# A change to a kernel

A Trainium2 kernel in raw Bass. Each change is traced through the code before it is run; then its result is given, and at the end why.

## The inputs

From the reference program:

~~~python
D_MODEL = 1024
BATCH = 1
SEQ = 2048
DEPTH = 2
DEC_BATCH = 1
DEC_SEQ = 64
PAST_LEN = 2048
CHUNK = 64
HEAD_DIM = 64
QBLK = 128
BRANCH_W = D_MODEL // 2
H_A = BRANCH_W // HEAD_DIM
A_BACK_CHUNKS = 8
A_WINDOW = A_BACK_CHUNKS * CHUNK
A_REL_CLIP = 128
H_B = BRANCH_W // HEAD_DIM
FORGET_BIAS_INIT = 4.0
H_C = BRANCH_W // HEAD_DIM
KV_C = max(1, H_C // 4)
C_WINDOW = 128
C_BACK_CHUNKS = C_WINDOW // CHUNK
H_D = BRANCH_W // HEAD_DIM
H_IDX = 4
D_IDX = 64
TOPK_MAX = 256
NUM_BUCKETS = 32
T5_MAX_DISTANCE = 128
NORM_EPS = 1e-6
NEG_INF = -1e30
N_AB = DEPTH - DEPTH // 2
N_CD = DEPTH // 2
D_A = H_A * HEAD_DIM
D_B = H_B * HEAD_DIM
D_C = H_C * HEAD_DIM
D_D = H_D * HEAD_DIM
D_MIX = D_A + D_B
AB_SIZES = (D_A, D_A, D_A, D_A, D_B, D_B, D_B, D_B, H_B)
CD_SIZES = (D_C, KV_C * HEAD_DIM, KV_C * HEAD_DIM, D_C, D_D, HEAD_DIM, HEAD_DIM, H_IDX * D_IDX, D_IDX, H_IDX, D_D)
P_AB = sum(AB_SIZES)
P_CD = sum(CD_SIZES)
kernel_name = 'hybrid_chunk_stream_encoder_step'
~~~

The reference program's inputs, by name, type and shape:

~~~text
x_prompt: float32 [1, 2048, 1024]
x_sample: float32 [1, 64, 1024]
cache_a_k: float32 [1, 1, 512, 8, 64]
cache_a_v: float32 [1, 1, 512, 8, 64]
cache_b_k: float32 [1, 1, 2048, 8, 64]
cache_b_v: float32 [1, 1, 2048, 8, 64]
cache_b_logf: float32 [1, 1, 2048, 8]
cache_c_k: float32 [1, 1, 128, 2, 64]
cache_c_v: float32 [1, 1, 128, 2, 64]
cache_d_k: float32 [1, 1, 2048, 64]
cache_d_v: float32 [1, 1, 2048, 64]
cache_d_idx: float32 [1, 1, 2048, 64]
norm_g: float32 [2, 1024]
w_in_ab: float32 [1, 1024, 4104]
b_forget: float32 [1, 8]
a_rel_table: float32 [1, 257, 8]
w_out_ab: float32 [1, 1024, 1024]
w_in_cd: float32 [1, 1024, 2756]
sinks_c: float32 [1, 8]
w_out_cd: float32 [1, 1024, 1024]
t5_table: float32 [32, 16]
final_g: float32 [1024]
~~~

## The kernel

This version passes the check below. Parts that the changes do not touch are left out, as marked.

~~~python
import numpy as np
import concourse.bass as bass
from concourse import mybir
from contextlib import ExitStack
F32 = mybir.dt.float32
BF16 = mybir.dt.bfloat16
F32R = mybir.dt.float32r
I32 = mybir.dt.int32
ALU = mybir.AluOpType
ACT = mybir.ActivationFunctionType
AX = mybir.AxisListType
P = 128
D = 1024
KT = D // P
SEQ = 2048
NB = SEQ // P + 1
LAST = NB - 1
ROWS = NB * P
HD = 64
PAIR = 2 * HD
HALF = D // 2
BANK = 512
CHUNK_TILES = BANK // P
TOPK = 256
NIDX = 4
RC = -(-ROWS // BANK)
TUNITS = HALF // P * RC
VW_W = 2 * HD + HD + NIDX
KC_U, KD_U, QI_U = 0, RC, 2 * RC
QG2_UNITS = 2 * TUNITS + 2 * NB
# ... lines 31 to 35 left out
SEL_BLOCKS = [*range(FIRST_SEL + 1, NB - N_SIGN + 1), FIRST_SEL, *range(NB - N_SIGN + 1, NB)]
NSEL = len(SEL_BLOCKS)
# ... lines 38 to 51 left out
def allocate(nc, stack, prefix):
# ... lines 53 to 57 left out
    def sb(name, shape, dt=F32):
        return stack.enter_context(nc.sbuf_tensor(f"{prefix}_{name}", shape, dt))
    def ps(name, shape=(P, BANK), dt=F32):
        return stack.enter_context(nc.psum_tensor(f"{prefix}_{name}", list(shape), dt))
    def sem(name):
        sems.append(nc.alloc_semaphore(f"{prefix}_{name}"))
        return sems[-1]
    return sb, ps, sem
class BiasTiles:
    def __init__(self, nc, d, sb, ps, sem):
        self.nc, self.d = nc, d
        H = self.H = 8
        LA, LT = 768, 384
# ... lines 71 to 79 stand in the diff
        self.mask = sb("mask", [P, 5 * P])
        self.bank = [ps(f"bank{k}") for k in range(4)]
        self.loaded, self.lines, self.rel, self.stored, self.flipped, self.kept, self.out = (sem(n) for n in (
            "b_loaded", "b_lines", "b_relative", "b_stored", "b_flipped", "b_kept", "b_out"))
        self.backs = [sem(f"b_back_in{k}") for k in range(3)]
        self.pieces = [(k, h, c, min(w, c + BANK)) for k, w in enumerate(widths) for h in range(H)
                       for c in range(0, w, BANK)]
        self.ends = [max(n for n, x in enumerate(self.pieces) if x[0] == k) + 1 for k in range(3)]
    def load(self, sp):
        d = self.d
        sp.dma_start(self.rev[:], d.a_rev).then_inc(self.loaded, 16)
        sp.dma_start(self.t5[:], d.t5_t).then_inc(self.loaded, 16)
        sp.dma_start(self.mask[:], d.mask_a).then_inc(self.loaded, 16)
        sp.dma_start(self.flip[:], d.flip).then_inc(self.loaded, 16)
# ... lines 94 to 103 stand in the diff
                sp.dma_start(self.tile[k][:, h, :],
                             bass.AP(line.tensor, (first + h) * length, [[1, P], [1, self.widths[k]]])
                             ).then_inc(self.backs[k], 16)
        for k, dst in enumerate((d.bias_a, d.bias_c, d.bias_d)):
            sp.wait_ge(self.kept, self.ends[k])
            sp.dma_start(dst.rearrange("h p n -> p h n"), self.tile[k][:]).then_inc(self.out, 16)
        sp.wait_ge(self.out, 48)
    def reverse(self, pe, n):
        k, h, c0, c1 = self.pieces[n]
        if n == 0:
            pe.wait_ge(self.loaded, 64)
        if n == 0 or self.pieces[n - 1][0] != k:
            pe.wait_ge(self.backs[k], 16 * self.H)
        if n >= 4:
            pe.wait_ge(self.kept, n - 3)
        self.nc.tensor.matmul(self.bank[n % 4][:, 0:c1 - c0], self.flip[:], self.tile[k][:, h, c0:c1],
                              start=True, stop=True).then_inc(self.flipped, 1)
    def draw(self, dve):
        nc, H, line_t, t5 = self.nc, self.H, self.line_t, self.t5
        dve.wait_ge(self.loaded, 64)
        nc.vector.tensor_copy(self.line_a[:, 0:512], self.rev[:, 0:1].broadcast_to([H, 512])).then_inc(self.lines, 1)
        nc.vector.tensor_copy(self.line_a[:, 512:768], self.rev[:, 1:257]).then_inc(self.lines, 1)
        for lo, hi, bucket in self.d.t5_runs:
# ... lines 127 to 133 stand in the diff
        dst, src = self.tile[k][:, h, c0:c1], self.bank[n % 4][:, 0:c1 - c0]
        by_tile = lambda ap: ap.rearrange("p (t c) -> p t c", c=P)
        if k == 0:
            self.nc.vector.tensor_tensor(dst, src, self.mask[:, c0:c1], ALU.add).then_inc(self.kept, 1)
        elif k == 1:
            self.nc.vector.tensor_tensor(by_tile(dst), by_tile(src), by_tile(self.mask[:])[:, 0:5:4, :], ALU.add
                                         ).then_inc(self.kept, 1)
        else:
            self.nc.vector.tensor_copy(dst, src).then_inc(self.kept, 1)
# ... lines 143 to 151 stand in the diff
        var = sb("var", [P, NB])
        expo = sb("expo", [P, 1])
        rstd = sb("rstd", [P, NB])
        g = sb("g", [P, KT])
        ident = sb("ident", [P, P])
        pT = [ps(f"pT{k}") for k in range(4)]
        consts, squared, varied, rooted, scaled, fixed, turned, kept, rounded, split = (sem(n) for n in (
            "consts", "squared", "varied", "rooted", "scaled", "fixed", "turned", "kept", "rounded", "split"))
        xin = [sem(f"xin{k}") for k in range(NX)]
        G = KT // CHUNK_TILES
        FIRST, EACH = 8, 4
        pieces_behind = lambda b: range(min((b - FIRST) * EACH, len(tiles.pieces)) if b >= FIRST else 0,
                                        min((b - FIRST + 1) * EACH, len(tiles.pieces)) if b >= FIRST else 0)
        assert pieces_behind(NB - 1).stop == len(tiles.pieces)
        with nc.Block() as block:
            @block.sync
            def _(sp):
                tiles.load(sp)
                sp.dma_start(g[:], d.g1).then_inc(consts, 16)
                sp.dma_start(ident[:], d.ident).then_inc(consts, 16)
                tiles.move(sp)
            @block.scalar
            def _(act):
                def load(b):
                    if b >= NX:
                        act.wait_ge(turned, (b - NX + 1) * G)
                    act.dma_start(x[b % NX][:], d.x[b * P:(b + 1) * P, :]).then_inc(xin[b % NX], 16)
                for b in range(NX):
                    load(b)
                def square(b):
                    act.wait_ge(xin[b % NX], 16 * (b // NX + 1))
                    if b >= 1:
# ... lines 184 to 207 stand in the diff
                for b in range(NB):
                    pe.wait_ge(scaled, b + 1)
                    for q in range(G):
                        u = b * G + q
                        if u >= 4:
                            pe.wait_ge(kept, u - 3)
                        for k in range(CHUNK_TILES):
                            f = (q * CHUNK_TILES + k) * P
                            last = nc.tensor.transpose(pT[u % 4][:, k * P:(k + 1) * P], x[b % NX][:, f:f + P], ident[:])
                        last.then_inc(turned, 1)
                    for n in pieces_behind(b):
                        tiles.reverse(pe, n)
            @block.vector
            def _(dve):
                def variance(b):
# ... lines 223 to 233 stand in the diff
                for b in range(NB):
                    if b + 1 < NB:
                        variance(b + 1)
                    if b >= 2:
                        dve.wait_ge(split, b - 1)
                    for q in range(G):
                        u = b * G + q
                        dve.wait_ge(turned, u + 1)
                        ks = slice(q * CHUNK_TILES, (q + 1) * CHUNK_TILES)
                        nc.vector.tensor_tensor(h[b % 2][:, ks, :],
# ... lines 244 to 254 stand in the diff
    return [(0, b) for b in range(NB)]
def project(nc, sems, hT, W, pA, stage, passes, groups, w_view, dests):
    w_in, w_free, mm, ev, stored, passed_sp = sems
    units = [(j, n, c, r) for j, (kind, _) in enumerate(groups) for n, (c, r) in enumerate(group_units(kind))]
    NU = len(units)
    ring = Ring(NU, len(pA))
    turns = len(groups) // 2
    def load(sp):
        with sp.Fori(0, passes) as i:
            for j, (kind, w) in enumerate(groups):
                sp.wait_ge(w_free[j % 2], i * turns + j // 2 + 1)
                sp.sem_inc(passed_sp, 1)
                sp.dma_start(W[j % 2][:, :, 0:w], w_view(i, j)).then_inc(w_in[j % 2], 16)
    def multiply(pe):
        for k in range(2):
            pe.sem_inc(w_free[k], 1)
        with pe.Fori(0, passes) as i:
            for u, (j, n, c, r) in enumerate(units):
# ... lines 273 to 276 left out
                pe.wait_ge(ev[s], ring.before(i, u) + 1)
                for k in range(KT):
                    if kind == "T":
                        w = min(BANK, ROWS - r * BANK)
                        last = nc.tensor.matmul(pA[s][:, 0:w], W[j % 2][:, k, c * P:(c + 1) * P],
                                                hT[:, k, r * BANK:r * BANK + w], start=(k == 0), stop=(k == KT - 1))
                    else:
                        last = nc.tensor.matmul(pA[s][:, 0:w], hT[:, k, r * P:(r + 1) * P],
# ... lines 285 to 289 left out
    def evacuate(eng, mine, scalar):
        for s in mine:
            eng.sem_inc(ev[s], 1)
        if scalar:
            for s in range(2):
                eng.sem_inc(stored[s], 16)
        with eng.Fori(0, passes) as i:
            for u, (j, n, c, r) in enumerate(units):
                w = BANK if groups[j][0] == "T" else groups[j][1]
                s = ring.slot(u)
                if s in mine:
                    eng.wait_ge(mm, i * NU + u + 1)
                    eng.wait_ge(stored[s], ring.before(i, u) * 16 + 16)
                    if scalar:
                        nc.scalar.activation(stage[s][:, 0:w], pA[s][:, 0:w], ACT.Copy).then_inc(ev[s], 1)
                    else:
                        nc.vector.tensor_copy(stage[s][:, 0:w], pA[s][:, 0:w]).then_inc(ev[s], 1)
                if scalar:
                    eng.wait_ge(ev[s], ring.through(i, u) + 1)
                    eng.dma_start(dests[j](i, n), stage[s][:, 0:w]).then_inc(stored[s], 16)
        if scalar:
            for s in range(2):
                eng.wait_ge(stored[s], passes * ring.per_pass[s] * 16 + 16)
    return load, multiply, evacuate
def project_semaphores(sem, banks=2):
    return ([sem(f"w_in{j}") for j in range(2)], [sem(f"w_free{j}") for j in range(2)],
            sem("products"), [sem(f"staged{s}") for s in range(banks)], [sem(f"stored{s}") for s in range(2)],
            sem("passed_sp"))
def project_ab(nc, d, h_hi, h_lo):
    GW = BANK // 2
    PASSES, GROUPS = 2, 4 * HALF // GW
    with ExitStack() as st:
        sb, ps, sem = allocate(nc, st, "ab")
# ... lines 323 to 325 left out
        stage = [sb(f"stage{s}", [P, BANK]) for s in range(2)]
# ... lines 327 to 333 left out
        pA = [ps(f"pA{s}") for s in range(2)]
# ... lines 335 to 337 left out
        raw_in, rounded, split, mm, passed_sp, passed_dve = (sem(n) for n in (
# ... lines 339 to 341 left out
        ev = [sem(f"staged{s}") for s in range(2)]
        stored = [sem(f"stored{s}") for s in range(2)]
        chunks = [(c, min(BANK, ROWS - c)) for c in range(0, ROWS, BANK)]
        units = []
        for j in range(GROUPS):
            mine = [(c, r) for c in range(GW // P) for r in range(RC)] if j < GROUPS // 2 else [(0, b) for b in range(NB)]
# ... lines 348 to 352 left out
        def dest(i, j, n):
            kind, half = j // 2, j % 2
            if kind < 2:
                return (d.q1, d.k1)[kind][bass.ds(i, 1), half * (GW // P * RC) + n].rearrange("g p c -> (g p) c")
# ... lines 357 to 365 left out
        def round_group(act, i, j):
            act.wait_ge(raw_in, i * (GROUPS * 16) + j * 16 + 16)
            act.wait_ge(w_free[j % 2], i * turns + j // 2 + 1)
            nc.scalar.activation(W_hi[j % 2][:], raw[:], ACT.Copy).then_inc(rounded, 1)
        def split_group(dve, i, j):
            dve.wait_ge(raw_in, i * (GROUPS * 16) + j * 16 + 16)
            dve.wait_ge(rounded, i * GROUPS + j + 1)
            nc.vector.tensor_tensor(W_lo[j % 2][:], raw[:], W_hi[j % 2][:].bitcast(F32), ALU.subtract).then_inc(split, 1)
        def evacuate(eng, mine, scalar, prepare):
            for s in mine:
                eng.sem_inc(ev[s], 1)
            if scalar:
                for s in range(2):
                    eng.sem_inc(stored[s], 16)
            prepare(eng, 0, 0)
            with eng.Fori(0, PASSES) as i:
                for u, (j, n, c, r) in enumerate(units):
                    w = BANK if j < GROUPS // 2 else GW
                    s = ring.slot(u)
                    if s in mine:
                        eng.wait_ge(mm, i * NU + u + 1)
                        eng.wait_ge(stored[s], ring.before(i, u) * 16 + 16)
                        if scalar:
                            nc.scalar.activation(stage[s][:, 0:w], pA[s][:, 0:w], ACT.Copy).then_inc(ev[s], 1)
                        else:
                            nc.vector.tensor_copy(stage[s][:, 0:w], pA[s][:, 0:w]).then_inc(ev[s], 1)
                    if scalar:
                        eng.wait_ge(ev[s], ring.through(i, u) + 1)
                        eng.dma_start(dest(i, j, n), stage[s][:, 0:w]).then_inc(stored[s], 16)
                    if n == PREFETCH:
                        prepare(eng, i + (j + 1) // GROUPS, (j + 1) % GROUPS)
            if scalar:
                for s in range(2):
                    eng.wait_ge(stored[s], PASSES * ring.per_pass[s] * 16 + 16)
        with nc.Block() as block:
            @block.sync
            def _(sp):
# ... lines 403 to 405 left out
                def load(at, i, j):
                    if not isinstance(at, int) or at > 0:
                        sp.wait_ge(split, at)
                        sp.sem_inc(passed_sp, 1)
                    src = d.w_ab[bass.ds(i * GROUPS + j, 1)].rearrange("g (k p) c -> p (g k) c", p=P)
                    sp.dma_start(raw[:], src).then_inc(raw_in, 16)
                load(0, 0, 0)
                load(1, 0, 1)
# ... lines 414 to 418 left out
                for j in range(2, GROUPS):
                    load(j, 0, j)
                with sp.Fori(1, PASSES) as i:
                    for j in range(GROUPS):
                        load(i * GROUPS + j, i, j)
                load(PASSES * GROUPS, 0, 0)
                sp.wait_ge(fst, 48)
            @block.gpsimd
            def _(pool):
                pool.wait_ge(fst, 48)
                pool.wait_ge(fsum, 2)
                for x, line in enumerate((az, seq_s)):
# ... lines 431 to 434 left out
                    nc.gpsimd.tensor_tensor(line[:], line[:], z[:], ALU.subtract).then_inc(nf_split, 1)
# ... lines 436 to 440 left out
            def _(pe):
# ... lines 442 to 444 left out
                for n, (c, w) in enumerate(chunks):
                    if n >= 2:
                        pe.wait_ge(fz, n - 1)
                    products(pF[n % 2][0:8, 0:w], lambda k: (wf_hi[:, k, :], wf_lo[:, k, :]),
                             lambda k: (h_hi[:, k, c:c + w], h_lo[:, k, c:c + w])).then_inc(fmm, 1)
                with pe.Fori(0, PASSES) as i:
                    for u, (j, n, c, r) in enumerate(units):
                        s = ring.slot(u)
                        if n == 0:
                            pe.wait_ge(split, i * GROUPS + j + 1)
                        pe.wait_ge(ev[s], ring.before(i, u) + 1)
                        if j < GROUPS // 2:
                            w = min(BANK, ROWS - r * BANK)
                            cols, rows = slice(c * P, (c + 1) * P), slice(r * BANK, r * BANK + w)
                            last = products(pA[s][:, 0:w], lambda k: (W_hi[j % 2][:, k, cols], W_lo[j % 2][:, k, cols]),
                                            lambda k: (h_hi[:, k, rows], h_lo[:, k, rows]))
                        else:
                            rows = slice(r * P, (r + 1) * P)
                            last = products(pA[s][:, 0:GW], lambda k: (h_hi[:, k, rows], h_lo[:, k, rows]),
# ... lines 464 to 469 left out
            def _(act):
                act.wait_ge(small, 48)
                nc.scalar.activation(wf_hi[:], wf[:], ACT.Copy).then_inc(wf_split, 1)
                round_group(act, 0, 0)
                act.wait_ge(chain, 1)
                nc.scalar.activation(az[:], az[:], ACT.Exp, scale=-1.0).then_inc(exped, 1)
# ... lines 476 to 479 left out
            def _(dve):
# ... lines 481 to 483 left out
                nc.vector.tensor_tensor(wf_lo[:], wf[:], wf_hi[:].bitcast(F32), ALU.subtract).then_inc(wf_split, 1)
# ... lines 485 to 489 left out
                nc.vector.scalar_tensor_tensor(az[:], z[:], -1.0, z[:], ALU.mult, ALU.max).then_inc(chain, 1)
                dve.wait_ge(lned, 1)
                nc.vector.scalar_tensor_tensor(z[:], z[:], 0.0, az[:], ALU.min, ALU.subtract).then_inc(gated, 1)
                dve.wait_ge(gated, 1)
                nc.vector.tensor_copy(seq_s[:, SEQ:ROWS], z[:, SEQ:ROWS]).then_inc(chain, 1)
                nc.vector.tensor_tensor_scan(az[:], zero[:].broadcast_to([8, ROWS]), z[:], 0.0,
                                             ALU.add, ALU.subtract).then_inc(fsum, 1)
                dve.wait_ge(chain, 2)
                nc.vector.tensor_tensor_scan(seq_s[:], zero[:].broadcast_to([8, ROWS]), seq_s[:], 0.0,
                                             ALU.add, ALU.subtract).then_inc(fsum, 1)
# ... lines 500 to 592 left out
def attention_by_keys(nc, d, caches, q_src, k_src, v_src, ck_src, cv_src, out_dst):
# ... lines 594 to 600 left out
    with ExitStack() as st:
        sb, ps, sem = allocate(nc, st, "attAB")
# ... lines 603 to 689 left out
        def round_item(act, h, n):
# ... lines 691 to 694 left out
            hi, w, scale = ((k_a, ROWS, 1.0), (q_a, ROWS, HD ** -0.5), (c_a, n_cache[h] * P, 1.0))[n]
            nc.scalar.activation(hi[j][:, 0:w], raw[m % 2][:, 0:w], ACT.Copy, scale=scale).then_inc(rounded, 1)
        def split_queries(dve, h):
            j, m = h % 2, ITEMS * h + 1
            dve.wait_ge(rounded, m + 1)
            nc.vector.tensor_scalar(q_b[j][0:FORGET, :], q_a[j][0:FORGET, :].bitcast(F32), only_q[0:FORGET, 0:1], None,
                                    ALU.mult).then_inc(copied, 1)
            dve.wait_ge(copied, h + 1)
            nc.vector.scalar_tensor_tensor(q_a[j][HD:P, :], raw[m % 2][HD:P, 0:ROWS], HD ** -0.5,
                                           q_a[j][HD:P, :].bitcast(F32), ALU.mult, ALU.subtract).then_inc(q_split, 1)
        def split_keys(pool, h, n):
            j, m = h % 2, ITEMS * h + n
            pool.wait_ge(rounded, m + 1)
# ... lines 708 to 721 left out
        with nc.Block() as block:
# ... lines 723 to 758 left out
            def _(pe):
# ... lines 760 to 765 left out
                def maximum(m):
# ... lines 767 to 780 left out
                    rows = slice(b * P, (b + 1) * P)
# ... lines 782 to 887 left out
            def _(act):
# ... lines 889 to 895 left out
                def keep_row(u):
# ... lines 897 to 900 left out
                    nc.scalar.activation(q_b[h % 2][SHIFT:FORGET, blocks[0] * P:blocks[0] * P + w],
                                         p_s[g % 3][SHIFT:FORGET, 0:w], ACT.Copy).then_inc(row_kept, 1)
                def keep(u):
# ... lines 904 to 907 left out
                    nc.scalar.activation(o_t[u % 2][:, 0:w], p_o[u % 2][0:VW, 0:w], ACT.Copy).then_inc(o_kept, 1)
# ... lines 909 to 922 left out
            def _(dve):
# ... lines 924 to 941 left out
                def negate(u):
# ... lines 943 to 953 left out
                    nc.vector.tensor_tensor(lo, nm[u % 2][:, 0:n, :], hi.bitcast(F32), ALU.subtract).then_inc(shifted, 1)
# ... lines 955 to 999 left out
                for tile, w in ((k_b, ROWS), (c_b, WIDEST * P)):
                    for j in pair:
                        nc.vector.tensor_scalar(tile[j][HD:AUX, :], tile[j][HD:AUX, :].bitcast(F32), shown[HD:AUX, 0:1], None,
                                                ALU.mult).then_inc(fixed, 1)
# ... lines 1004 to 1074 left out
        turns = lambda b: range(-(-self.tiles[b] // CHUNK_TILES)) if kind == "D" else range(0)
# ... lines 1076 to 1118 left out
def attention_by_blocks(nc, d, kind, q_first, key_srcs, out_dst):
# ... lines 1120 to 1127 left out
    with ExitStack() as st:
        sb, ps, sem = allocate(nc, st, "att" + kind)
# ... lines 1130 to 1232 left out
        with nc.Block() as block:
            @block.sync
            def _(sp):
                sp.dma_start(ident[:], d.ident).then_inc(consts, 16)
                sp.dma_start(bias[:], (d.bias_c if kind == "C" else d.bias_d).rearrange("h p n -> p h n")).then_inc(consts, 16)
                if kind == "C":
                    sp.dma_start(sink[:], d.sinks.broadcast_to([P, HEADS])).then_inc(consts, 16)
# ... lines 1240 to 1450 left out
            def _(act):
                def round_keys(m):
# ... lines 1453 to 1455 left out
                    nc.scalar.activation(hi[g][:], raw[m % 2][:, 0:w], ACT.Copy).then_inc(key_rounded, 1)
                def round_queries(b):
# ... lines 1458 to 1460 left out
                    nc.scalar.activation(q_a[b % NQ][:], q_raw[b % NRAW][:], ACT.Copy, scale=HD ** -0.5).then_inc(q_rounded, 1)
                def keep_mask(b, k):
# ... lines 1463 to 1468 left out
                    nc.scalar.activation(msk_t[b % 2][:, k * BANK:k * BANK + w], p_s[g % 3][:, 0:w], ACT.Copy).then_inc(mask_kept, 1)
                def keep_row(u):
# ... lines 1471 to 1473 left out
                    nc.scalar.activation(q_b[b % NQ][SHIFT:AUX, x * GROUP:(x + 1) * GROUP, :],
                                         p_s[g % 3][SHIFT:AUX, :].rearrange("p (h n) -> p h n", n=P), ACT.Copy).then_inc(row_kept, 1)
# ... lines 1476 to 1489 left out
                def keep(u):
# ... lines 1491 to 1493 left out
                    nc.scalar.activation(o_t[u % 2][:], p_o[u % 2][0:VW, :], ACT.Copy).then_inc(o_kept, 1)
# ... lines 1495 to 1521 left out
            def _(dve):
# ... lines 1523 to 1528 left out
                def split_queries(b):
                    s = b % NQ
                    dve.wait_ge(q_copied, b + 1)
                    nc.vector.scalar_tensor_tensor(q_a[s][HD:P], q_raw[b % NRAW][HD:P], HD ** -0.5, q_a[s][HD:P].bitcast(F32),
                                                   ALU.mult, ALU.subtract).then_inc(q_split, 1)
# ... lines 1534 to 1562 left out
                def negate(u):
# ... lines 1564 to 1575 left out
                    nc.vector.tensor_tensor(lo, nm[u % 2][:], hi.bitcast(F32), ALU.subtract).then_inc(shifted, 1)
# ... lines 1577 to 1594 left out
                def output(u):
# ... lines 1596 to 1608 left out
                    nc.vector.tensor_tensor(o[b % 2][:, x * GROUP * HD:(x + 1) * GROUP * HD].rearrange("p (h c) -> p h c", c=HD),
                                            view[:, :, 0:HD], rs[u % 2][:].broadcast_to([P, GROUP, HD]), ALU.mult).then_inc(o_out, 1)
# ... lines 1611 to 1653 left out
def mix_out(nc, d, tag, o_dram, gate_of, w_dram, x_dram, g_dram, hT, rows_dram):
    final = hT is None
    with ExitStack() as st:
        sb, ps, sem = allocate(nc, st, tag)
# ... lines 1658 to 1660 left out
        expo = sb("expo", [P, 1])
# ... lines 1662 to 1669 left out
        sq = [sb(f"sq{k}", [P, D]) for k in pair]
# ... lines 1671 to 1673 left out
        var = [sb(f"var{k}", [P, 1]) for k in pair]
        rstd = [sb(f"rstd{k}", [P, 1]) for k in pair]
        G = KT // CHUNK_TILES
# ... lines 1677 to 1682 left out
        (rows_in, x_in, sig, gated, mixed, m_turned, m_rounded, m_kept, multiplied, added, squared, varied, rooted, normed,
         h_turned, h_kept, stored) = ([sem(f"{n}{k}") for k in pair] for n in (
# ... lines 1685 to 1711 left out
        with nc.Block() as block:
            @block.sync
            def _(sp):
# ... lines 1715 to 1721 left out
                def load(n, s):
                    if isinstance(n, int) and n == 0 and s == 1:
                        weights()
                    rows = bass.ds((n * 2 + s) * P, P)
                    sp.wait_ge(m_turned[s], n * G)
                    sp.sem_inc(passed_sp, 1)
                    sp.dma_start(o[s][:], o_dram[rows, :]).then_inc(rows_in[s], 16)
                    sp.dma_start(gt[s][:, 0:HALF], gate_of[0][rows, :]).then_inc(rows_in[s], 16)
                    sp.dma_start(gt[s][:, HALF:D], gate_of[1][rows, :]).then_inc(rows_in[s], 16)
                def load_x(n, s):
                    rows = bass.ds((n * 2 + s) * P, P)
                    sp.wait_ge(normed[s], n)
                    sp.sem_inc(passed_sp, 1)
                    sp.wait_ge(stored[s], n * 16)
                    sp.sem_inc(passed_sp, 1)
                    sp.dma_start(x[s][:], x_dram[rows, :]).then_inc(x_in[s], 16)
                in_turn(sp, load, load_x)
            @block.scalar
            def _(act):
# ... lines 1741 to 1744 left out
                def lead(n, s):
                    if is_first(n, s):
                        sigmoid(0, 0)
                        for k in range(KT):
                            act.wait_ge(w_in[k % NRAW], 16 * (k // NRAW + 1))
                            nc.scalar.activation(W_hi[:, k, :], raw[k % NRAW][:], ACT.Copy).then_inc(w_rounded, 1)
                    act.wait_ge(multiplied[s], n)
                    for q in range(G):
                        act.wait_ge(m_turned[s], n * G + q + 1)
# ... lines 1754 to 1758 left out
                def trail(n, s):
                    act.wait_ge(added[s], n * G + G)
                    act.wait_ge(varied[s], n)
                    nc.scalar.activation(sq[s][:], x[s][:], ACT.Square, accum_out=ss[s][:]).then_inc(squared[s], 1)
                    if final:
                        act.wait_ge(stored[s], n * 16)
                    else:
                        act.dma_start(rows_dram[bass.ds((n * 2 + s) * P, P), :], x[s][:]).then_inc(stored[s], 16)
                        act.wait_ge(h_turned[s], n * G)
                    act.wait_ge(rooted[s], n + 1)
                    nc.scalar.activation(xn[s][:], x[s][:], ACT.Copy, scale=rstd[s][:]).then_inc(normed[s], 1)
                    if final:
                        act.wait_ge(h_kept[s], n + 1)
                        act.dma_start(rows_dram[bass.ds((n * 2 + s) * P, P), :], xn[s][:]).then_inc(stored[s], 16)
                in_turn(act, lead, trail)
                act.wait_ge(stored[0], (LAST // 2 + 1) * 16)
                act.wait_ge(stored[1], (LAST // 2) * 16)
            @block.gpsimd
            def _(pool):
                nc.gpsimd.memset(expo[:], -0.5).then_inc(fixed, 1)
                pool.wait_ge(fixed, 1)
                def gate(n, s):
                    pool.wait_ge(sig[s], n + 1)
                    pool.wait_ge(rows_in[s], n * 48 + 48)
                    nc.gpsimd.tensor_tensor(gt[s][:], gt[s][:], sg[s][:], ALU.mult).then_inc(gated[s], 1)
                    pool.wait_ge(gated[s], n + 1)
                    nc.gpsimd.tensor_tensor(o[s][:], o[s][:], gt[s][:], ALU.mult).then_inc(mixed[s], 1)
# ... lines 1786 to 1790 left out
                def trail(n, s):
                    pool.wait_ge(varied[s], n + 1)
                    pool.wait_ge(normed[s], n)
                    nc.gpsimd.tensor_tensor(rstd[s][:], var[s][:], expo[:], ALU.pow).then_inc(rooted[s], 1)
                in_turn(pool, lead, trail)
            @block.tensor
            def _(pe):
# ... lines 1798 to 1807 left out
                def multiply(n, s):
                    if is_first(n, s):
                        pe.wait_ge(w_split, KT)
                    pe.wait_ge(m_kept[s], n * G + G)
                    pe.wait_ge(added[s], n * G)
# ... lines 1813 to 1836 left out
            def _(dve):
# ... lines 1838 to 1842 left out
                def lead(n, s):
                    for q in range(G):
                        dve.wait_ge(m_rounded[s], n * G + q + 1)
                        ks = slice(q * CHUNK_TILES, (q + 1) * CHUNK_TILES)
                        nc.vector.tensor_tensor(m_lo[s][:, ks, :], pM[q][:].rearrange("p (k n) -> p k n", k=CHUNK_TILES),
                                                m_hi[s][:, ks, :].bitcast(F32), ALU.subtract).then_inc(m_kept[s], 1)
                def keep_normed(n, s):
                    for q in range(G):
                        dve.wait_ge(h_turned[s], n * G + q + 1)
                        ks = slice(q * CHUNK_TILES, (q + 1) * CHUNK_TILES)
                        nc.vector.tensor_tensor(hT[:, ks, bass.ds((n * 2 + s) * P, P)],
                                                pH[q][:].rearrange("p (k n) -> p k n", k=CHUNK_TILES),
                                                g[:, ks].unsqueeze(2).broadcast_to([P, CHUNK_TILES, P]),
                                                ALU.mult).then_inc(h_kept[s], 1)
                def trail(n, s):
# ... lines 1858 to 1862 left out
                    dve.wait_ge(squared[s], n + 1)
                    dve.wait_ge(rooted[s], n)
                    nc.vector.tensor_scalar(var[s][:], ss[s][:], 1.0 / D, EPS, ALU.mult, ALU.add).then_inc(varied[s], 1)
                    if final:
                        dve.wait_ge(normed[s], n + 1)
                        nc.vector.tensor_tensor(xn[s][:], xn[s][:], g[:], ALU.mult).then_inc(h_kept[s], 1)
# ... lines 1869 to 1873 left out
def project_index(nc, d, hT):
    with ExitStack() as st:
        sb, ps, sem = allocate(nc, st, "ix")
        W = [sb("W0", [P, KT, BANK]), sb("W1", [P, KT, VW_W])]
        stage = [sb(f"stage{s}", [P, BANK]) for s in range(2)]
        pA = [ps(f"pA{s}") for s in range(2)]
        sems = project_semaphores(sem)
        with nc.Block() as block:
            load, multiply, evacuate = project(
                nc, sems, hT, W, pA, stage, 1, [("T", BANK), ("N", VW_W)],
# ... lines 1884 to 1893 left out
def index_scores(nc, d, sc):
    with ExitStack() as st:
        sb, ps, sem = allocate(nc, st, "is")
# ... lines 1897 to 1922 left out
        with nc.Block() as block:
            @block.sync
            def _(sp):
# ... lines 1926 to 1932 left out
                def queries(n):
# ... lines 1934 to 1937 left out
                    for half in halves:
                        for h in range(NIDX):
                            u = QI_U + h // 2 * RC + b // CHUNK_TILES
# ... lines 1941 to 1949 left out
            def _(pe):
                pe.wait_ge(cleared, 2)
                for u, (n, h, a, w, _) in enumerate(units):
# ... lines 1953 to 1959 left out
                    ks = slice(a * P, (a + w) * P)
# ... lines 1961 to 1968 left out
            def _(act):
                def queries(n):
# ... lines 1971 to 1973 left out
                    nc.scalar.activation(q2[n % 2][:], q_raw[n % 2][:], ACT.Copy).then_inc(q_rounded, 1)
                def round_keys(m):
                    act.wait_ge(k_in, (m + 1) * 32)
                    hi, lo, w = keys[m]
                    nc.scalar.activation(hi[:], k_raw[:, 0:w], ACT.Copy).then_inc(k_rounded, 1)
# ... lines 1979 to 1991 left out
            def _(dve):
                def queries(n):
                    dve.wait_ge(q_in[n % 2], (n // 2 + 1) * 16 * 2 * NIDX)
                    dve.wait_ge(q_rounded, n + 1)
                    lo = slice(HD, PAIR)
                    nc.vector.tensor_tensor(q2[n % 2][lo], q_raw[n % 2][lo], q2[n % 2][lo].bitcast(F32), ALU.subtract
                                            ).then_inc(q_split, 1)
                def split_keys(m):
# ... lines 2000 to 2002 left out
                    nc.vector.tensor_tensor(lo[0:HD], k_raw[0:HD, 0:w], hi[0:HD].bitcast(F32), ALU.subtract
# ... lines 2004 to 2007 left out
                for u, (n, h, a, w, end) in enumerate(units):
# ... lines 2009 to 2017 left out
                    if h == 0:
                        nc.vector.tensor_scalar(dst, rl[u % 3][:, 0:w * P], weight, None, ALU.mult).then_inc(summed, 1)
                    else:
                        dve.wait_ge(summed, place[(n, h - 1, a)] + 1)
                        nc.vector.scalar_tensor_tensor(dst, rl[u % 3][:, 0:w * P], weight, dst, ALU.mult, ALU.add
# ... lines 2023 to 2027 left out
def top_k(nc, d, sc, sem, sb):
# ... lines 2029 to 2033 left out
    kept = sb("kept", [P, NSEL])
# ... lines 2035 to 2048 left out
    STEPS, TOPBIT = 32, -2 ** 31
# ... lines 2050 to 2053 left out
    def search(dve):
# ... lines 2055 to 2062 left out
        for s in range(STEPS):
            bit = STEPS - 1 - s
# ... lines 2065 to 2089 left out
    def remember(dve, s):
        if s == 0:
            nc.vector.tensor_copy(kept[:], cnt[0][:]).then_inc(remembered, 1)
        else:
            dve.wait_ge(remembered, s)
            nc.vector.copy_predicated(kept[:], pred[s % 2][:], cnt[s % 2][:]).then_inc(remembered, 1)
# ... lines 2096 to 2106 left out
    def masks(dve):
        tail = slice(NOWN, NSEL)
        done = STEPS * NOWN
        dve.wait_ge(turned, STEPS)
        remember(dve, STEPS - 1)
# ... lines 2112 to 2120 left out
        for k in range(N_SIGN):
# ... lines 2122 to 2124 left out
            nc.vector.tensor_scalar(junk[0][:, 0:w], sc[n][:], T[:, n:n + 1], -LOWEST, ALU.is_le, ALU.mult
                                    ).then_inc(fixed, 1)
            dve.wait_ge(fixed, 3 + 2 * k)
            nc.vector.tensor_tensor_reduce(out=rank[:, 0:w], in0=junk[0][:, 0:w], in1=sc[n][:], scale=1.0,
# ... lines 2129 to 2132 left out
        dve.wait_ge(remembered, STEPS)
        nc.vector.copy_predicated(T[:, tail], pred[0][:, tail], above[:]).then_inc(fixed, 1)
        nc.vector.tensor_tensor(kept[:, tail], kept[:, tail], limit[:, tail], ALU.subtract).then_inc(fixed, 1)
        dve.wait_ge(fixed, at + 2)
        nc.vector.scalar_tensor_tensor(kept[:, tail], kept[:, tail], 2.0 * TOPK - 0.5, cnt[0][:, tail],
                                       ALU.add, ALU.subtract).then_inc(fixed, 1)
        dve.wait_ge(fixed, at + 3)
        nc.vector.copy_predicated(kept[:, tail], pred[0][:, tail], cnt[0][:, tail]).then_inc(fixed, 1)
        dve.wait_ge(fixed, at + 4)
        nc.vector.tensor_scalar(left[:], kept[:], -1.0, TOPK + 0.5, ALU.mult, ALU.add).then_inc(fixed, 1)
# ... lines 2143 to 2149 left out
        for n, w in enumerate(widths):
# ... lines 2151 to 2153 left out
            nc.vector.tensor_tensor_scan(rank[:, 0:w], junk[n % 2][:, 0:w], zero[:].broadcast_to([P, w]), 0.0,
# ... lines 2155 to 2163 left out
            nc.vector.tensor_tensor(gate[:, 0:w], junk[n % 2][:, 0:w], gate[:, 0:w], ALU.mult).then_inc(chosen, 1)
# ... lines 2165 to 2167 left out
    def open_gate(act, n):
# ... lines 2169 to 2171 left out
            act.wait_ge(chosen, 2 * n)
        else:
            act.wait_ge(signed, STEPS * N_SIGN)
        nc.scalar.activation(gate[:, 0:w], rank[:, 0:w], ACT.Sign, bias=room[:, n:n + 1], scale=-1.0).then_inc(gated, 1)
    def leave(act, n):
        act.wait_ge(chosen, 2 * n + 2)
        nc.scalar.activation(out[n], more[:, 0:widths[n]], ACT.Copy, scale=-NEG, bias=NEG).then_inc(outed, 1)
    def send(sp, n):
        sp.wait_ge(outed, n + 1)
        sp.dma_start(d.select[SEL_BLOCKS[n], :, 0:widths[n]], out[n]).then_inc(sent, 16)
    return search, signs, masks, open_gate, leave, send, sent
def project_cd(nc, d, hT, sc):
    with ExitStack() as st:
# ... lines 2185 to 2191 stand in the diff
        w_view = lambda j: d.w_cd[j].rearrange("(k p) c -> p k c", p=P)
        search, signs, masks, open_gate, leave, send, sent = top_k(nc, d, sc, sem, sb)
# ... lines 2194 to 2200 stand in the diff
        while int(LEAD + u * PACE) < STEPS:
            in_step[int(LEAD + u * PACE)].append(u)
            u += 1
        for k in range(EARLY):
            in_mask[0].append(u)
            u += 1
        tiles = 0
        for n, b in enumerate(SEL_BLOCKS):
            tiles += b + 1
            while u < QG2_UNITS and tiles >= TILES:
                in_mask[n + 1].append(u)
                u += 1
                tiles -= TILES
        in_mask[NSEL] += range(u, QG2_UNITS)
        with nc.Block() as block:
            _, multiply, _ = project(nc, sems, hT, W, pA, stage, 1, groups, None, None)
            @block.sync
            def _(sp):
                def load(j):
                    sp.wait_ge(w_free[j % 2], j // 2 + 1)
                    sp.dma_start(W[j % 2][:], w_view(j)).then_inc(w_in[j % 2], 16)
                def store(u):
                    sp.wait_ge(ev[u % BANKS], u // BANKS + 2)
                    sp.dma_start(rows[u * P:(u + 1) * P, :], stage[u % 2][:]).then_inc(stored[u % 2], 16)
                    if u in last_of:
                        load(last_of[u] + 2)
                load(0)
                load(1)
                for s in range(STEPS):
# ... lines 2230 to 2234 left out
                    send(sp, n)
                    for u in in_mask[n + 1]:
                        store(u)
                for s in range(2):
                    sp.wait_ge(stored[s], QG2_UNITS // 2 * 16)
                sp.wait_ge(sent, 16 * NSEL)
            block.tensor(multiply)
            @block.scalar
            def _(act):
                for bank in range(BANKS):
                    act.sem_inc(ev[bank], 1)
                def evacuate(u):
                    act.wait_ge(mm, u + 1)
                    if u >= 2:
                        act.wait_ge(stored[u % 2], u // 2 * 16)
                    nc.scalar.activation(stage[u % 2][:], pA[u % BANKS][:], ACT.Copy).then_inc(ev[u % BANKS], 1)
                for s in range(STEPS):
                    at = {3: in_step[s][0:1], N_SIGN - 1: in_step[s][1:]}
                    for k in range(N_SIGN):
                        for u in at.get(k, []):
                            evacuate(u)
                        signs(act, s, k)
                for u in in_mask[0]:
                    evacuate(u)
                for n in range(NSEL):
                    open_gate(act, n)
                    leave(act, n)
                    for u in in_mask[n + 1]:
                        evacuate(u)
            @block.vector
            def _(dve):
                search(dve)
                masks(dve)
def t5_runs():
    half, exact, far = 16, 8, 128
    rel = np.arange(384) - 255
    n = np.abs(rel)
    large = exact + (np.log(np.maximum(n, 1).astype(np.float32) / np.float32(exact))
                     / np.float32(np.log(far / exact)) * np.float32(half - exact)).astype(np.int32)
    bucket = np.where(rel > 0, half, 0) + np.where(n < exact, n, np.minimum(large, half - 1))
    cuts = [0] + [m for m in range(1, 384) if bucket[m] != bucket[m - 1]] + [384]
    return [(a, b, int(bucket[a])) for a, b in zip(cuts[:-1], cuts[1:])]
def encoder_step(nc, d):
    d.t5_runs = t5_runs()
    def units_of(units, first, rows):
        return units[bass.ds(first, RC), rows].rearrange("r p c -> p r c")
    def half(j):
        return slice(j * HD, (j + 1) * HD)
    def tiles_of(ap):
        return ap.rearrange("(t p) c -> p t c", p=P)
    with ExitStack() as st:
        h_hi, h_lo = (st.enter_context(nc.sbuf_tensor(n, [P, KT, ROWS], F32R)) for n in ("h_hi", "h_lo"))
        first_norm(nc, d, h_hi, h_lo)
        project_ab(nc, d, h_hi, h_lo)
    cached = ((d.cache_a_k, d.cache_a_v), (d.cache_b_k, d.cache_b_v))
    cols = lambda h: slice(h % HEADS * HD, (h % HEADS + 1) * HD)
    attention_by_keys(nc, d, {"A": d.cache_a_k.shape[1] // P, "B": SEQ // P},
                      lambda h: units_of(d.q1[h // HEADS], h % HEADS // 2 * RC, half(h % 2)),
                      lambda h: units_of(d.k1[h // HEADS], h % HEADS // 2 * RC, half(h % 2)),
# ... lines 2294 to 2297 left out
    with ExitStack() as st:
        hT = st.enter_context(nc.sbuf_tensor("hT_cd", [P, KT, ROWS], F32))
        mix_out(nc, d, "mix1", d.o, (d.gate1[0], d.gate1[1]), d.w_out_ab, d.x, d.g2, hT, d.x1)
        sc = [st.enter_context(nc.sbuf_tensor(f"score{b}", [P, (b + 1) * P], F32)) for b in SEL_BLOCKS]
# ... lines 2302 to 2304 left out
    def keys_c(g):
        mine, v = slice(g * HD, (g + 1) * HD), d.vw[:, g * HD:(g + 1) * HD]
        return (d.kq[KC_U:KC_U + RC, mine].rearrange("r p c -> p r c"), d.cache_c_k[mine, :],
                tiles_of(v[0:SEQ, :]), v[SEQ:ROWS, :], tiles_of(d.cache_c_v[:, mine]))
    def keys_d(g):
        v = d.vw[:, 2 * HD:3 * HD]
        return (d.kq[KD_U:KD_U + RC, 0:HD].rearrange("r p c -> p r c"), d.cache_d_k,
                tiles_of(v[0:SEQ, :]), v[SEQ:ROWS, :], tiles_of(d.cache_d_v))
    attention_by_blocks(nc, d, "C", 0, keys_c, lambda b: d.o2[b * P:(b + 1) * P, 0:HALF])
    attention_by_blocks(nc, d, "D", TUNITS, keys_d, lambda b: d.o2[b * P:(b + 1) * P, HALF:D])
    gates2 = [d.qg2[2 * TUNITS + g * NB:2 * TUNITS + (g + 1) * NB].rearrange("b p c -> (b p) c") for g in range(2)]
    mix_out(nc, d, "mix2", d.o2, gates2, d.w_out_cd, d.x1, d.g3.broadcast_to([P, D]), None, d.y)
def kernel(**inputs):
# ... lines 2318 to 2334 left out
    pad = _np.zeros((ROWS - SEQ - 64, D), _np.float32)
# ... lines 2336 to 2345 left out
    give("w_ab", w[:, cols].reshape(D, 16, HALF // 2).transpose(1, 0, 2))
# ... lines 2347 to 2358 left out
    give("g3", a["final_g"].reshape(1, D))
# ... lines 2360 to 2375 left out
    scratch("line_a", (8, 768))
    scratch("line_t", (16, 384))
    scratch("line_d", (16, 384))
# ... lines 2379 to 2381 left out
    scratch("q1", (2, TUNITS, P, BANK))
# ... lines 2383 to 2386 left out
    scratch("o", (ROWS, D))
    scratch("o2", (ROWS, D))
    scratch("x1", (ROWS, D))
    scratch("select", (NB, P, ROWS), BF16)
    outs = ("y", "logf", "k1", "v1", "kq", "vw")
    scratch("y", (ROWS, D), kind="ExternalOutput")
    scratch("logf", (8, ROWS), kind="ExternalOutput")
    scratch("k1", (2, TUNITS, P, BANK), kind="ExternalOutput")
    scratch("v1", (2, ROWS, HALF), kind="ExternalOutput")
    scratch("kq", (TUNITS, P, BANK), kind="ExternalOutput")
# ... lines 2397 to 2400 left out
    p, s = slice(0, SEQ), slice(SEQ, SEQ + 64)
    def lay(block, rows, heads):
        part = block[rows]
        shape = (1, 1, part.shape[0]) + ((heads, HD) if heads else (HD,))
        return _np.ascontiguousarray(part).reshape(shape)
    def rows_first(units):
        return units.reshape(HALF // P, RC, P, BANK).transpose(1, 3, 0, 2).reshape(RC * BANK, HALF)
# ... lines 2408 to 2413 left out
    wa, wc = slice(SEQ - 512, SEQ), slice(SEQ - 128, SEQ)
# ... lines 2415 to 2419 left out
~~~

## The check

Each version is built for the chip and then run in the instruction-level simulator with its race detector on. The run must end, and the outputs must be finite and agree with the reference within bounds. A version can fail by a data race, a semaphore race, a deadlock, NaN or inf, wrong values, a read of memory that it has not written, or a refusal by the build. The simulator fills memory that was never written with NaN and refuses most reads of bytes that still belong to an earlier tile. The race detector takes semaphore waits and drains, with what follows from them, as order. Queue order serves between TensorE's matmuls and transposes, except in the row-tile case below; on another engine it does not order a compute instruction's write after an earlier compute instruction's read, whatever the distance. It also counts as data races, when nothing orders them, two engines on one PSUM bank and 32-partition quadrant, reads included; two matmuls from different row tiles of one tiling mode into one bank and quadrant; and two Pool instructions in which different Q7 cores both read or both write the same 16 partitions, the cores being counted from each operand's start partition. A wait on an engine's compute instruction covers its earlier compute instructions. Most reads of SBUF or PSUM bytes last written under another tensor's name are refused, padding included.

## Change 1, to the kernel above

~~~diff
--- before.py
+++ after.py
@@ -71,9 +71,9 @@
         self.lengths = (LA, LT)
         self.rev = sb("rev", [H, 257])
         self.t5 = sb("t5", [2 * H, 32])
-        self.line_a = sb("line_a", [H, LA])
+        lines = sb("lines", [32 + 2 * H, LA])
+        self.line_a, self.line_d = lines[0:H, :], lines[32:32 + 2 * H, 0:LT]
         self.line_t = sb("line_t", [2 * H, LT])
-        self.line_d = sb("line_d", [2 * H, LT])
         self.flip = sb("flip", [P, P])
         self.widths = widths = [5 * P, 2 * P, 2 * P]
         self.tile = [sb(f"tile{k}", [P, H, w]) for k, w in enumerate(widths)]
@@ -94,10 +94,10 @@
     def move(self, sp):
         d, (LA, LT) = self.d, self.lengths
         sp.wait_ge(self.lines, 2 + len(d.t5_runs))
-        sp.dma_start(d.line_a, self.line_a[:]).then_inc(self.stored, 16)
+        sp.dma_start(d.line_a, self.line_a).then_inc(self.stored, 16)
         sp.dma_start(d.line_t, self.line_t[:]).then_inc(self.stored, 16)
         sp.wait_ge(self.rel, 1)
-        sp.dma_start(d.line_d, self.line_d[:]).then_inc(self.stored, 16)
+        sp.dma_start(d.line_d, self.line_d).then_inc(self.stored, 16)
         sp.wait_ge(self.stored, 48)
         for k, (line, first, length) in enumerate(((d.line_a, 0, LA), (d.line_t, 0, LT), (d.line_d, self.H, LT))):
             for h in range(self.H):
@@ -127,7 +127,7 @@
             nc.vector.tensor_copy(line_t[:, lo:hi], t5[:, bucket:bucket + 1].broadcast_to([2 * H, hi - lo])
                                   ).then_inc(self.lines, 1)
         dve.wait_ge(self.lines, 2 + len(self.d.t5_runs))
-        nc.vector.tensor_scalar(self.line_d[:], line_t[:], t5[:, 15:16], None, ALU.subtract).then_inc(self.rel, 1)
+        nc.vector.tensor_scalar(self.line_d, line_t[:], t5[:, 15:16], None, ALU.subtract).then_inc(self.rel, 1)
     def keep(self, dve, n):
         k, h, c0, c1 = self.pieces[n]
         dve.wait_ge(self.flipped, n + 1)
@@ -143,9 +143,9 @@
 def first_norm(nc, d, h_hi, h_lo):
     with ExitStack() as st:
         sb, ps, sem = allocate(nc, st, "norm1")
-        NX = 3
+        NX = 4
         x = [sb(f"x{k}", [P, D]) for k in range(NX)]
-        sq = sb("sq", [P, D])
+        sq = sb("sq", [P, D], BF16)
         tiles = BiasTiles(nc, d, sb, ps, sem)
         h = [sb(f"h{k}", [P, KT, P]) for k in range(2)]
         ss = sb("ss", [P, NB])
@@ -184,24 +184,41 @@
                         act.wait_ge(squared, b)
                     nc.scalar.activation(sq[:], x[b % NX][:], ACT.Square,
                                          accum_out=ss[:, b:b + 1]).then_inc(squared, 1)
+                def round_rows(b):
+                    act.wait_ge(kept, (b + 1) * G)
+                    nc.scalar.activation(h_hi[:, :, b * P:(b + 1) * P], h[b % 2][:], ACT.Copy).then_inc(rounded, 1)
                 square(0)
                 for b in range(NB):
                     if b + 1 < NB:
                         square(b + 1)
-                    act.wait_ge(kept, (b + 1) * G)
-                    nc.scalar.activation(h_hi[:, :, b * P:(b + 1) * P], h[b % 2][:], ACT.Copy).then_inc(rounded, 1)
-                    if b + NX < NB:
-                        load(b + NX)
+                    act.wait_ge(rooted, b + 1)
+                    act.wait_ge(squared, b + 1)
+                    nc.scalar.activation(x[b % NX][:], x[b % NX][:], ACT.Copy, scale=rstd[:, b:b + 1]).then_inc(scaled, 1)
+                    if b >= 1:
+                        round_rows(b - 1)
+                        if b - 1 + NX < NB:
+                            load(b - 1 + NX)
+                round_rows(NB - 1)
             @block.gpsimd
             def _(pool):
+                def root(b):
+                    pool.wait_ge(varied, b + 1)
+                    nc.gpsimd.tensor_tensor(rstd[:, b:b + 1], var[:, b:b + 1], expo[:], ALU.pow).then_inc(rooted, 1)
+                def leave(b):
+                    pool.wait_ge(rounded, b + 1)
+                    rows = slice(b * P, (b + 1) * P)
+                    nc.gpsimd.tensor_tensor(h_lo[:, :, rows], h[b % 2][:], h_hi[:, :, rows].bitcast(F32), ALU.subtract
+                                            ).then_inc(split, 1)
                 nc.gpsimd.memset(expo[:], -0.5).then_inc(fixed, 1)
                 pool.wait_ge(fixed, 1)
                 for b in range(NB):
-                    pool.wait_ge(varied, b + 1)
-                    nc.gpsimd.tensor_tensor(rstd[:, b:b + 1], var[:, b:b + 1], expo[:], ALU.pow).then_inc(rooted, 1)
-                    pool.wait_ge(rooted, b + 1)
-                    nc.gpsimd.tensor_tensor(x[b % NX][:], x[b % NX][:], rstd[:, b:b + 1].broadcast_to([P, D]), ALU.mult
-                                            ).then_inc(scaled, 1)
+                    if b >= 2:
+                        pool.wait_ge(split, b - 1)
+                    root(b)
+                    if b >= 1:
+                        pool.wait_ge(rooted, b + 1)
+                        leave(b - 1)
+                leave(NB - 1)
             @block.tensor
             def _(pe):
                 pe.wait_ge(consts, 32)
@@ -223,11 +240,6 @@
                     dve.wait_ge(squared, b + 1)
                     nc.vector.tensor_scalar(var[:, b:b + 1], ss[:, b:b + 1], 1.0 / D, EPS, ALU.mult, ALU.add
                                             ).then_inc(varied, 1)
-                def leave(b):
-                    dve.wait_ge(rounded, b + 1)
-                    rows = slice(b * P, (b + 1) * P)
-                    nc.vector.tensor_tensor(h_lo[:, :, rows], h[b % 2][:], h_hi[:, :, rows].bitcast(F32), ALU.subtract
-                                            ).then_inc(split, 1)
                 tiles.draw(dve)
                 variance(0)
                 dve.wait_ge(consts, 32)
@@ -244,11 +256,8 @@
                                                 pT[u % 4][:].rearrange("p (k n) -> p k n", k=CHUNK_TILES),
                                                 g[:, ks].unsqueeze(2).broadcast_to([P, CHUNK_TILES, P]),
                                                 ALU.mult).then_inc(kept, 1)
-                    if b >= 1:
-                        leave(b - 1)
                     for n in pieces_behind(b):
                         tiles.keep(dve, n)
-                leave(NB - 1)
 def group_units(kind):
     if kind == "T":
         return [(c, r) for c in range(HALF // P) for r in range(RC)]
@@ -2185,7 +2194,7 @@
         sb, ps, sem = allocate(nc, st, "cd")
         W = [sb(f"W{j}", [P, KT, BANK]) for j in range(2)]
         stage = [sb(f"stage{s}", [P, BANK]) for s in range(2)]
-        BANKS = 4
+        BANKS = 8
         pA = [ps(f"pA{s}") for s in range(BANKS)]
         sems = project_semaphores(sem, BANKS)
         w_in, w_free, mm, ev, stored, passed_sp = sems
@@ -2194,7 +2203,7 @@
         groups = [("T", BANK), ("T", BANK), ("N", BANK), ("N", BANK)]
         last_of = {TUNITS - 1: 0, 2 * TUNITS - 1: 1}
         rows = d.qg2.rearrange("u p c -> (u p) c")
-        STEPS, LEAD, PACE, EARLY, TILES = 32, 2, 0.6, 4, 6
+        STEPS, LEAD, PACE, EARLY, TILES = 32, 4, 0.56, 4, 6
         in_step = [[] for _ in range(STEPS)]
         in_mask = [[] for _ in range(NSEL + 1)]
         u = 0
~~~

### Trace

1. The diff, hunk by hunk.
 - `BiasTiles.__init__`: `line_a` and `line_d` become views of one tensor `lines` [48, 768], at partitions 0..7 and 32..47. The separate `line_d` goes.
 - `move`: the DMAs take the views without `[:]`.
 - `draw`: the `tensor_scalar` writes the view at partition 32.
 - `first_norm` head: `NX` 3 to 4; `sq` becomes BF16.
 - Scalar, Pool, Vector streams: the x scaling moves from Pool to ScalarE, and the `h_lo` subtraction moves from VectorE to Pool. Semaphores touched: `squared`, `varied`, `rooted`, `scaled`, `rounded`, `split`, `kept`, `turned`, `xin`.
 - `project_cd`: `BANKS` 4 to 8, affecting `pA`, `ev` and the ring; `LEAD, PACE` become 4, 0.56.

2. `lines`: the view `lines[32:48, 0:384]` is written entirely by the `tensor_scalar` and read by one DMA after `sp.wait_ge(self.rel, 1)`. Its tensor input `line_t` and pointer scalar `t5` both start at partition 0, and the output starts at 32 with 16 partitions. The rows 8..31 that nobody writes are never read. `line_a` columns 0:512 and 512:768 are both written before `lines` reaches its full count. Nothing is wrong here.

3. SBUF in `first_norm`, bytes per partition. `h_hi` and `h_lo`: 2 x 8 x 2176 x 4 = 139264. x: 4 x 4096 = 16384, giving 155648. `sq` 2048: 157696. `rev` 1028, `t5` 128, `lines` 3072, `line_t` 1536, `flip` 512: 163972. `tile` 20480 + 8192 + 8192: 200836. `mask` 2560: 203396. `h` 8192: 211588. `ss`, `var`, `rstd` 204, `expo` 4, `g` 32, `ident` 512: 212340. Padding of the odd sizes to 32 bytes adds about 140, for 212480. The Trainium skill's SBUF page gives about 208 KiB usable, 212992. It fits with a few hundred bytes left. PSUM there is `pT` 4 plus `bank` 4, eight banks.

4. ScalarE stream by hand, G = 2. After `square(0)`, b=0: `square(1)`, waits `rooted` 1 and `squared` 1, scales x[0]. b=1: `square(2)`, waits `rooted` 2 and `squared` 2, scales x[1]; `round_rows(0)` waits `kept` 2; `load(4)` waits `turned` 2 and refills x[0]. The in-place scale follows its square by the `squared` wait. The refill follows the transposes of block 0, which in turn waited for `scaled` 1. `square(4)` at b=3 waits `xin[0]` 32. Last trip b=16 has no square, scales x[0], rounds block 15, then `round_rows(16)` waits `kept` 34. Each access has a wait.

5. Can Pool and ScalarE block each other? Pool b=0: `root(0)`. b=1: `root(1)`, then `leave(0)` needs `rounded` 1. ScalarE needs only `rooted` 2 before `round_rows(0)`, and `root(1)` comes before `leave(0)`. b=2: Pool waits `split` 1, then `root(2)`; ScalarE waits `rooted` 3 after having issued `round_rows(0)`. VectorE at b=2 runs `variance(3)` needing `squared` 4, given by `square(3)`, which ScalarE issues at its b=2 before waiting on the root. VectorE then waits `split` 1. At b=8 it waits `split` 7, from `leave(6)`, which needs `rounded` 7, issued in ScalarE trip 7. The end closes with `leave(16)` after `rounded` 17. No cycle.

6. Pool operands: `leave` reads `h` and `h_hi`, writes `h_lo`, all SBUF and starting at partition 0, so each Q7 core keeps its own rows. `rounded` comes after `kept`, so VectorE's writes of `h` are covered too. VectorE rewrites `h[b % 2]` after `dve.wait_ge(split, b - 1)`, which covers Pool's reads and, through `rounded`, ScalarE's. Pool's `root` and `leave` write disjoint tensors. `rstd` reaches ScalarE through `rooted`. BF16 `sq` is scratch in SBUF; `ss` remains F32. This half holds.

7. `project_cd` with `BANKS = 8`: `pA` takes 8 banks of 2 KiB, all of PSUM, and `top_k(nc, d, sc, sem, sb)` receives no `ps`. `ev` starts at 1 per bank; after unit u it is u//8 + 2, which is what `store` waits for. Unit 8 on bank 0 needs `ev[0]` 2, unit 0's evacuation. Unit u on stage u%2 waits `stored` u//2*16. Counts agree.

8. Placement: 4 + 0.56u < 32 gives u = 0..49, then 4 early units to 53, and the remaining 20 of 74 go with the masks, the tail range catching any rest. `store` and `evacuate` walk the same lists. `load(2)` follows `store(19)` and needs only group 0's multiplies. No deadlock appears.

9. What does each bank hold when it is evacuated? ROWS = 17 x 128 = 2176, RC = 5, and `group_units("T")` runs r inside c. The product of a "T" unit is written with `w = min(BANK, ROWS - r * BANK)`: 512 for r = 0..3, and 2176 - 2048 = 128 for r = 4. The evacuation is `nc.scalar.activation(stage[u % 2][:], pA[u % BANKS][:], ACT.Copy)`, all 512 columns, whatever r is.
 - With four banks, units 0..3 fill pA0..pA3 completely; unit 4 (c=0, r=4) lands in pA0, whose columns 128:512 still hold unit 0's finite values under the same name.
 - With eight banks, units 0..3 fill pA0..pA3, and unit 4 goes to pA4 as its first use. Only columns 0:128 are written. Columns 128:512 of `pA4` have no writer in `project_cd` before unit 4's evacuation.

10. Does anything else fill pA4? The body of `Ring` is left out, but the evacuation indexes `pA[u % BANKS]` and stores wait on `ev[u % BANKS]`; unit 4 is pA4 there regardless. The next full writer of pA4 is unit 12 (c=2, r=2, w=512), which waits on `ev[4]` for unit 4's own evacuation. The printed ScalarE body only increments `ev` and runs `signs` before evacuating, and VectorE runs `search` and `masks`; none of the three is handed a PSUM tensor. The lines left out of `multiply` sit around the waits and the end of each unit; the printed matmuls write `[:, 0:w]` only. So the read of pA4 columns 128:512 is unfilled.

11. How does it show? The physical banks were used earlier: `first_norm` occupied all eight with `pT` and `bank`. The bytes behind pA4 thus last belonged to another tensor's name, and the check refuses such a read; had they never been written, they would be NaN. Either way the read itself is the fault, before any output comparison.

12. Weighing: the reworked `first_norm` is ordered by `rooted`, `squared`, `rounded` and `split`, and fits. The certain fault on every schedule is unit 4's evacuation in `project_cd`, reading 384 columns of a bank of which only 128 were written. The forecast is a refused read of bytes that still hold another tensor's data.

Verdict before the run: it reads memory that it has not written, or goes out of bounds (chance of passing: 4 in 100).

### Result

The version read memory that it had not written, or went out of bounds.

~~~text
RuntimeError: Attempt to read data for psum tensor cd_pA4 (id: 39) accessed memory that's potentially conflicting with
  - mix1_pY2 (line 61, 
~~~

## Trying a fix

Step 9 found it: unit 4 evacuates all 512 columns of `pA4`, of which 128 were written. The cut message names `cd_pA4` (id 39) and, with line 61, `mix1_pY2` as the bytes' earlier owner, not step 11's tensors. `BANKS = 8` exposed it; the evacuation must stop at the written width.

~~~diff
--- before.py
+++ after.py
@@ -2257,5 +2257,6 @@
                     if u >= 2:
                         act.wait_ge(stored[u % 2], u // 2 * 16)
-                    nc.scalar.activation(stage[u % 2][:], pA[u % BANKS][:], ACT.Copy).then_inc(ev[u % BANKS], 1)
+                    w = min(BANK, ROWS - u % RC * BANK) if u < 2 * TUNITS else BANK
+                    nc.scalar.activation(stage[u % 2][:, 0:w], pA[u % BANKS][:, 0:w], ACT.Copy).then_inc(ev[u % BANKS], 1)
                 for s in range(STEPS):
                     at = {3: in_step[s][0:1], N_SIGN - 1: in_step[s][1:]}
~~~

`TUNITS` is 20, a multiple of `RC`, so `u % RC` is r for units 0..39 and the copied width matches the matmul's. The store still sends 512 columns, but units 0 and 1 fill both stages first, so the padding is finite. No semaphore count changes and no space is added. The narrow `project` and `project_ab` units reuse two banks, which already passed. The remaining risk is a later fault or race that this refusal hid. Chance of passing: 88 in 100.

The patched version passed the check.

The run confirms that copying only the written width removes the refused read and that nothing behind it fails; the patched version was not run on a chip. The patch cures the fault: unwritten columns are no longer read. It gives up no overlap and no part of the change. `project` and `project_ab` still read full width, which is safe there with two banks. No run tested the pacing or the Pool rework alone.

## Why change 1 failed

The rule comes from the check: most reads of bytes last written under another tensor's name are refused, padding included. Before the change the same full-width read was legal, because `BANKS = 4` put each narrow unit in a bank that a full unit had already filled. A chip would likely copy stale bytes into padding beyond `ROWS`, without effect on the outputs; this was not run, and the lines that read those units back are left out.

The trace in hindsight. The forecast of a refused read was right, and steps 9 and 10 decided it. Step 11 supports the earlier owner with `first_norm`, a loose argument, since later phases used the banks too; the message names `mix1_pY2`. Step 10 leaned on the left-out lines of `multiply` and of `Ring`, and the message agrees with its reading. The patched version keeps the reworked `first_norm`, the `lines` tensor and the new pacing and passes, which bears out the conclusions of steps 2 to 8. For step 3 it shows that the tensors fit, though it does not confirm the exact total of 212480 bytes.

To carry over. When a ring of PSUM banks grows, find the first unit to use each new bank and compare the columns its matmuls write with the columns the evacuation reads. A full-width read of a short unit may have been legal only because an earlier full unit had used the same bank.
